# A change to a kernel

A Trainium2 kernel in raw Bass. Each change is traced through the code before it is run; then its result is given, and at the end why.

## The inputs

From the reference program:

~~~python
D_MODEL = 1024
BATCH = 1
SEQ = 512
DEPTH = 1
DEC_BATCH = 8
DEC_SEQ = 1
PAST_LEN = 4096
PAGE_SIZE = 128
MLSTM_HEADS = 4
MLSTM_WIDTH = D_MODEL
MLSTM_HEAD_DIM = MLSTM_WIDTH // MLSTM_HEADS
CHUNK = 128
S5_WIDTH = D_MODEL // 2
S5_GROUP = 16
S5_GROUPS = S5_WIDTH // S5_GROUP
S5_STATE = 64
D_FF = -(-(8 * D_MODEL) // (3 * 256)) * 256
P_TOTAL = 4 * MLSTM_WIDTH + 2 * MLSTM_HEADS + S5_WIDTH + 2 * D_MODEL
EPS = 1e-6
kernel_name = "mlstm_s5_gated_hybrid_step"
~~~

The reference program's inputs, by name, type and shape:

~~~text
x_prompt: float32 [1, 512, 1024]
x_sample: float32 [8, 1, 1024]
state_mlstm_C: float32 [1, 8, 4, 256, 256]
state_mlstm_n: float32 [1, 8, 4, 256]
state_mlstm_m: float32 [1, 8, 4]
state_s5_re: float32 [1, 8, 32, 64]
state_s5_im: float32 [1, 8, 32, 64]
norm_mix_g: float32 [1, 1024]
w_in: float32 [1, 1024, 6664]
b_in: float32 [1, 6664]
mlstm_norm_g: float32 [1, 1024]
w_a: float32 [1, 1024, 1024]
s5_A_re: float32 [1, 32, 64]
s5_A_im: float32 [1, 32, 64]
s5_log_dt: float32 [1, 32]
s5_B_re: float32 [1, 32, 64, 16]
s5_B_im: float32 [1, 32, 64, 16]
s5_C_re: float32 [1, 32, 16, 64]
s5_C_im: float32 [1, 32, 16, 64]
s5_D: float32 [1, 512]
w_glu: float32 [1, 512, 512]
b_glu: float32 [1, 512]
w_b: float32 [1, 512, 1024]
w_out: float32 [1, 1024, 1024]
norm_ffn_g: float32 [1, 1024]
w_ff1: float32 [1, 1024, 2816]
w_ff3: float32 [1, 1024, 2816]
w_ff2: float32 [1, 2816, 1024]
norm_final_g: float32 [1024]
~~~

## The kernel

This version passes the check below. Parts that the changes do not touch are left out, as marked.

~~~python
from contextlib import ExitStack
import concourse.bass as bass
from concourse import mybir
F32 = mybir.dt.float32
F32R = mybir.dt.float32r
ALU = mybir.AluOpType
ACT = mybir.ActivationFunctionType
P = 128
D = 1024
KC = D // P
SEQ, NS = 512, 8
T = SEQ + NS
HALVES = ((0, 256), (256, 264))
H, DH = 4, 256
NE = DH // P
SC = SEQ // P
# ... lines 17 to 23 left out
RING = 3
EPS = 1e-6
N_GATES = 0
N_MIX = 1
PER_HEAD = 9
# ... lines 29 to 67 left out
    def plus(self, k):
        return At(self.static + k, self.coef, self.i)
# ... lines 70 to 87 left out
        self.eng, self.sem, self.n, self.base, self.coef, self.i = eng, sem, 0, 0, 0, None
# ... lines 89 to 93 left out
    def add(self, ins):
        ins.then_inc(self.sem, 1)
        self.n += 1
    def settle(self):
        self.eng.wait_ge(self.sem, self.n if self.i is None else self.coef * self.i + self.n)
    def do(self, ins):
        self.add(ins)
        self.settle()
def build(nc, wst, xt, small, apar, vbias, c0, y_o, cp_o, mp_o, s5p_o, cs_o, ns_o, ms_o, s5s_o):
    v_scr = nc.dram_tensor("v_scratch", (NS, DH), F32, kind="Internal").ap()
    mb_scr = nc.dram_tensor("max_scratch", (H, 2, SEQ), F32, kind="Internal").ap()
    ha_scr = nc.dram_tensor("heads_scratch", (P, KC - NE, T), F32, kind="Internal").ap()
    ctx = ExitStack()
    with ctx:
        def sem(name):
            return ctx.enter_context(nc.semaphore(name))
        cursor = [-(-nc.sbuf_base // 64) * 64]
        def sb(name, shape, dt=F32, at=None, pad=0):
            n = 4
            for d in shape[1:]:
                n *= d
            if at is not None:
                assert at + n <= nc.sbuf_usable_end
                return nc.alloc_sbuf_tensor_at(name, shape, dt, offset=at)
            t = nc.alloc_sbuf_tensor_at(name, shape, dt, offset=cursor[0])
            cursor[0] += -(-(n + pad) // 64) * 64
            return t
# ... lines 121 to 143 left out
        MB = sb("max_rows", [P, 2, SEQ])
# ... lines 145 to 150 left out
        S = sb("s5_state", [P, 2, PAIRS, NCOL])
# ... lines 152 to 155 left out
        vS = sb("v_samples", [P, DH], pad=1536)
        s5p = sb("s5_prompt_out", [P, 2, 16])
        at_wt = cursor[0]
        Wt = sb("attn_weights", [P, SC, SEQ])
        KS = sb("k_scaled", [P, SC, DH])
        V = sb("V", [P, SC, DH + 1], pad=256)
        assert cursor[0] - at_wt >= 4 * KC * T
# ... lines 163 to 171 stand in the diff
        spl = sb("sample_small", [P, 5, NE * NS])
        st = sb("s5_sample_tmp", [P, 2, 2 * PAIRS * NS])
        wk4 = sb("wk_columns", [P, SC])
        m_out = sb("m_out", [H, 1 + NS])
        dn = sb("den_columns", [P, SC])
        sq4 = sb("square_sums", [P, SC])
        a_tile = sb("abar_tile", [P, 2, 3, 64 + PAIRS])
        at_cs = cursor[0]
        CS = sb("c_samples", [P, NS, NE, DH])
# ... lines 181 to 185 left out
        vB = sb("v_spread", [P, NS, DH], at=at_wt)
        def tokens_of(h):
            flat = BA[:].rearrange("p k c n -> p (k c n)") if h == H - 1 else kT[:].rearrange("p e t -> p (e t)")[:, 0:SC * DH]
            return flat.rearrange("p (i e) -> p i e", i=SC)
# ... lines 190 to 197 left out
        def hpv(name):
            return hp[:, :, HP[name][0]:HP[name][1]]
        ident = smv("ident")
# ... lines 201 to 205 left out
        gt = [sb(f"gate_tmp{k}", [H, T], at=at_wt + 4 * T * k) for k in range(5)]
# ... lines 207 to 209 left out
        par = sb("a_params", [P, 3, 272], at=at_os)
        tp = [sb(f"s5_setup{k}", [P, 272], at=at_os + 3328 + 1088 * k) for k in range(7)]
        tb = [sb(f"bbar_tmp{k}", [P, 512], at=at_ba + 2048 * k) for k in range(4)]
        tb2 = [sb(f"bbar_tmp_b{k}", [P, 512], at=at_vb + 2048 * k) for k in range(4)]
        sel = sb("sel_rows", [H, H, P], at=at_wt + 4 * T * 5 + 2048)
        r24 = sb("sample_gates", [H, 24], at=at_wt + 4 * T * 5 + 4096)
        av = gt[2][:, 0:SEQ]
# ... lines 217 to 247 left out
        G = ctx.enter_context(nc.psum_tensor("G", [P, 4, 512], F32))
        Q = ctx.enter_context(nc.psum_tensor("Q", [P, 4, 512], F32))
        A, B = 0, 2
        def gate_tile(g, m):
            return SG[:, 2 * m + g, :] if m < 2 else (t1, t2)[g][:]
        def gate_pair(g, m):
            return B if g == 0 or m >= 3 else A
        def mix_pair(g, m):
            return A if g == 1 or m >= 3 else B
# ... lines 257 to 260 left out
        unit_done = sem("unit_done")
# ... lines 262 to 264 left out
        consts, rows_in, fexp, fln, gates_ready = sem("consts"), sem("rows_in"), sem("fexp"), sem("fln"), sem("gates_ready")
        r24_raw, r24_ready, cols_done, cols_used = sem("r24_raw"), sem("r24_ready"), sem("cols_done"), sem("cols_used")
        s5_dt, s5_arg, s5_mag, s5_ang, s5_trig = sem("s5_dt"), sem("s5_arg"), sem("s5_mag"), sem("s5_ang"), sem("s5_trig")
        s5_den, s5_rden, s5_params = sem("s5_den"), sem("s5_rden"), sem("s5_params")
        pow_ready, f_ready, bbar_ready = sem("pow_ready"), sem("f_ready"), sem("bbar_ready")
        dve_own, act_own, pool_own = sem("dve_own"), sem("act_own"), sem("pool_own")
        u_ready, k0_ready, k1_ready, q0_ready, q1_ready = (sem(n) for n in ("u_ready", "k0_ready", "k1_ready", "q0_ready", "q1_ready"))
        built_ba, baq_act, uq_ready = sem("built_ba"), sem("baq_act"), sem("uq_ready")
        built, ca_built, ca_ready = sem("built"), sem("ca_built"), sem("ca_ready")
        conv_done, conv_used = sem("conv_done"), sem("conv_used")
        x_done = sem("x_done")
# ... lines 276 to 282 stand in the diff
        squared, norm_root, hn_ready, ht_done = sem("squared"), sem("norm_root"), sem("hn_ready"), sem("ht_done")
        kt_done, ks_ready, c_done, co_ready = sem("kt_done"), sem("ks_ready"), sem("c_done"), sem("co_ready")
        y_done, y_raw, ys_ready = sem("y_done"), sem("y_raw"), sem("ys_ready")
        c_in, vs_out, vb_spread, c_scaled, c_new = sem("c_in"), sem("vs_out"), sem("vb_spread"), sem("c_scaled"), sem("c_new")
# ... lines 287 to 301 left out
        def bcast(ap, axis, shape):
            return ap.unsqueeze(axis).broadcast_to(shape)
# ... lines 304 to 326 left out
        def _(act):
# ... lines 328 to 332 left out
            def after(n):
                act.wait_ge(unit_done, n.val(1, 1))
# ... lines 335 to 339 left out
            for k in range(KC):
                act.wait_ge(x_in[k // 2], 16)
                act.activation(x_sq[:, k, :], X[:, k, :], ACT.Square).then_inc(sq_ready, 1)
                if k == 1:
                    act.wait_ge(par_in, 16)
                    act.activation(par[:, 2, :], par[:, 2, :], ACT.Exp).then_inc(s5_dt, 1)
            act.wait_ge(s5_arg, 1)
            act.activation(tp[0][:], tp[0][:], ACT.Exp).then_inc(s5_mag, 1)
# ... lines 348 to 351 left out
            for half, (c0_, w) in enumerate(HALVES):
                act.wait_ge(sq_summed, half + 1)
                act.activation(rx[:, c0_:c0_ + w], Q[:, 2 + half, 0:w], ACT.Sqrt, bias=eps[:, 0:1], scale=1.0 / D).then_inc(rx_root, 1)
# ... lines 355 to 357 left out
            for half, (c0_, w) in enumerate(HALVES):
                for k in range(KC):
                    act.wait_ge(xg_ready, KC * half + k + 1)
                    copy(HH[:, k, c0_:c0_ + w], xg[k % 2][:, c0_:c0_ + w]).then_inc(hh_ready, 1)
                if half == 0:
                    act.wait_ge(s5_ang, 1)
                    act.activation(tp[4][:], tp[1][:], ACT.Sin).then_inc(s5_trig, 1)
                    act.activation(tp[5][:], tp[3][:], ACT.Sin, bias=half_pi[:, 0:1], scale=-1.0).then_inc(s5_trig, 1)
# ... lines 366 to 369 left out
            for half in range(2):
                act.activation(ub[:, 32 * half:32 * half + 32, :], G[:, B + half, 0:256].rearrange("p (b t) -> p b t", t=L),
                               ACT.Identity, bias=par_of(0, "bias")[:, 0:1])
            act.activation(YS[:, 0, SEQ:T], G[:, B + 1, 256:264], ACT.Identity, bias=par_of(0, "bias")[:, 0:1]).then_inc(u_ready, 1)
            after(At(2))
            act.wait_ge(rows_in, 1)
            act.activation(gt[2][:], gt[2][:], ACT.Exp, scale=-1.0).then_inc(fexp, 1)
            act.wait_ge(fexp, 1)
            act.activation(gt[2][:], gt[2][:], ACT.Ln, bias=1.0).then_inc(fln, 1)
            def take_q(e):
                lo, hi = (G[:, B, 0:256], G[:, B + 1, 0:264]) if e == 0 else (Q[:, 0, 0:256], Q[:, 1, 0:264])
                bias = par_of(0, "bias")[:, 3 + e:4 + e]
                act.wait_ge(unit_done, N_MIX + 4 + e)
                act.activation(qT[:, e, 0:256], lo, ACT.Identity, bias=bias)
                act.activation(qT[:, e, 256:T], hi, ACT.Identity, bias=bias).then_inc((q0_ready, q1_ready)[e], 1)
            after(At(N_MIX + 2))
            after(At(N_MIX + 3))
# ... lines 387 to 397 stand in the diff
                    act.wait_ge(mix_raw, m)
                t, pair, bias = gate_tile(g, m), gate_pair(g, m), b_merge[:, 2 * m + g:2 * m + g + 1]
                act.activation(t[:, 0:256], G[:, pair, 0:256], ACT.Sigmoid, bias=bias)
                act.activation(t[:, 256:T], G[:, pair + 1, 0:264], ACT.Sigmoid, bias=bias).then_inc(gate_ready, 1)
                high(At(gate_at(g, m) + RING))
            def glu(m):
                if m % 2 == 1:
                    after(At(AT_GLU + m // 2))
                else:
                    act.wait_ge(glu_sig, m // 2 + 1)
# ... lines 408 to 413 stand in the diff
            def body(h):
                n = At(N_MIX + PER_HEAD * h)
                def spread(q):
                    for jj in range(PAIRS):
                        for g in range(2):
                            last = copy(BAQ[32 * q:32 * q + 32, jj, :, :, 64 * g:64 * g + 64], step_rows(jj, q),
                                        scale=parity[32 * jj:32 * jj + 32, g:g + 1])
                    return last
                def pad_ca():
                    act.wait_ge(ca_built, h + 1)
                    for g in range(2):
                        r = slice(64 * g, 64 * g + 64)
# ... lines 426 to 428 left out
                def scale_cs():
                    act.wait_ge(c_in, 16 * h + 16)
                    for b in range(NS):
                        last = copy(CS[:, b, :, :], CS[:, b, :, :], scale=par_of(h, "samp")[:, b:b + 1])
                    last.then_inc(c_scaled, 1)
                if h >= 1:
                    act.wait_ge(built_ba, h + 1)
                    act.wait_ge(x_done, h)
# ... lines 437 to 442 stand in the diff
                else:
                    act.wait_ge(ha_ready, h)
                    act.wait_ge(mb_in, 16 * h)
                if h == 0:
                    act.activation(hpv("ecol"), hpv("ecol"), ACT.Exp, scale=-1.0).then_inc(ecol_ready, 1)
                for j in range(SC):
# ... lines 449 to 460 stand in the diff
                    act.wait_ge(vs_out, 16 * h + 16)
                    act.wait_ge(num_done, h + 1)
                    act.dma_start(vB[:].rearrange("p b e -> p (b e)"), v_scr.rearrange("b e -> (b e)").partition_broadcast(P)).then_inc(vb_spread, 16)
                if h == 0:
                    scale_cs()
                act.wait_ge(unit_done, n.val(1, 8))
                act.activation(oS[:, 0, 0:256], G[:, B, 0:256], ACT.Sigmoid, bias=par_of(h, "bias")[:, 5:6])
                act.activation(oS[:, 0, 256:T], G[:, B + 1, 0:264], ACT.Sigmoid, bias=par_of(h, "bias")[:, 5:6]).then_inc(o0_ready, 1)
                high(n.plus(7 + RING))
                if h == 0:
                    act.wait_ge(built_ba, 1)
                    act.wait_ge(bbar_ready, 1)
                    spread(0)
                    spread(1).then_inc(baq_act, 1)
# ... lines 475 to 482 left out
                for j in range(SC):
                    last = copy(KS[:, j, :], G[:, B + j // 2, 256 * (j % 2):256 * (j % 2) + 256], scale=wk4[:, j:j + 1])
                last.then_inc(ks_ready, 1)
                act.wait_ge(unit_done, n.val(1, 9))
                act.activation(oS[:, 1, 0:256], G[:, A, 0:256], ACT.Sigmoid, bias=par_of(h, "bias")[:, 6:7])
                act.activation(oS[:, 1, 256:T], G[:, A + 1, 0:264], ACT.Sigmoid, bias=par_of(h, "bias")[:, 6:7]).then_inc(o1_ready, 1)
# ... lines 489 to 499 left out
                for d in range(NE):
                    last = copy(CO[:, d, :], G[:, A + d, 0:DH + 1])
                last.then_inc(co_ready, 1)
                act.wait_ge(conv_done, h + 1)
                for jj in range(PAIRS):
                    for q in range(4):
                        last = copy(KZ[32 * q:32 * q + 32, jj, q:L, :],
                                    Q[32 * jj:32 * jj + 32, 3, 0:32 * (L - q)].rearrange("p (d c) -> p d c", c=32))
                last.then_inc(conv_used, 1)
                def root_of_norm():
                    act.wait_ge(squared, h + 1)
                    act.activation(sq4[:], sq4[:], ACT.Sqrt, bias=eps[:, 0:1], scale=1.0 / DH).then_inc(norm_root, 1)
                act.wait_ge(num_used, h + 1)
                for i in range(SC):
# ... lines 514 to 524 left out
                copy(emt[:], Q[:, 2, :]).then_inc(r_ready, 1)
# ... lines 526 to 541 left out
                act.activation(rs, Q[:, 2, 0:NS], ACT.Sqrt, bias=eps[:, 0:1], scale=1.0 / DH).then_inc(rms_root, 1)
                if h == H - 1:
                    root_of_norm()
                elif h >= 1:
# ... lines 546 to 551 stand in the diff
            act.wait_ge(small_out, 80)
            act.wait_ge(ha_in, 16)
            for k in range(KC - NE):
# ... lines 555 to 588 left out
            act.activation(fr[:, 0:256], Q[:, 2, 0:256], ACT.Sqrt, bias=eps[:, 0:1], scale=1.0 / D)
            act.activation(fr[:, 256:T], Q[:, 3, 0:264], ACT.Sqrt, bias=eps[:, 0:1], scale=1.0 / D).then_inc(fr_root, 1)
# ... lines 591 to 606 left out
            act.activation(fr[:, 256:T], Q[:, 3, 0:264], ACT.Sqrt, bias=eps[:, 0:1], scale=1.0 / D).then_inc(fin_root, 1)
# ... lines 608 to 612 left out
        def _(pool):
# ... lines 614 to 617 left out
            def add(o, a, b):
                own.do(tt(o, a, b, ALU.add))
# ... lines 620 to 640 left out
            def form_f():
# ... lines 642 to 651 left out
                tt(t[2], t[5], t[2], ALU.mult).then_inc(f_ready, 1)
                pool.wait_ge(f_ready, 1)
# ... lines 654 to 739 left out
            def spread_uq(h):
                pool.wait_ge(u_ready, h + 1)
                ut = YS[:, h, 0:SEQ].rearrange("p (h q b) -> p h q b", h=2, q=4)
                for jj in range(PAIRS):
                    r = slice(32 * jj, 32 * jj + 32)
# ... lines 745 to 750 left out
                pool.wait_ge(uq_ready, h + 1)
            guards = [0]
            def guard(s, value):
# ... lines 754 to 761 stand in the diff
                guard(exp_ready, h + 1)
                for j in range(SC):
# ... lines 764 to 768 left out
                if h < H - 1:
                    pool.dma_start(MB[:, 0, :], mb_scr[h + 1, 0].partition_broadcast(P)).then_inc(mb_in, 16)
            def body(h):
# ... lines 772 to 775 left out
                    pool.wait_ge(conv_done, h)
                build_bp(h)
# ... lines 778 to 785 stand in the diff
                    build_ba(h + 1)
                    pool.wait_ge(built_ba, h + 2)
                    pool.wait_ge(ca_ready, h + 1)
                    build_ca(h + 1)
                guard(co_ready, h + 1)
                pool.dma_start(cp_o[h:h + 1].rearrange("a p n -> (a p) n"), CO[:].rearrange("p a b -> p (a b)")).then_inc(co_out, 16)
                guard(c_new, h + 1)
                guard(smp_done, h + 1)
                pool.dma_start(cs_o[h:h + 1].rearrange("a p n -> (a p) n"), CS[:].rearrange("p a b c -> p (a b c)")).then_inc(cs_out, 16)
                if h < H - 1:
                    guard(cs_out, 16 * h + 16)
                    load_cs(h + 1)
                    pool.wait_ge(uq_used, h + 1)
                    spread_uq(h + 1)
# ... lines 800 to 806 stand in the diff
            mul(t[6], ai, ai)
            tt(t[2], t[2], t[6], ALU.add).then_inc(s5_den, 1)
# ... lines 809 to 819 left out
            guard(qn_ready, H)
# ... lines 821 to 823 left out
            guard(s5s_ready, H)
            pool.dma_start(s5s_o, s0).then_inc(small_out, 16)
            guard(scanned, H)
            pool.dma_start(s5p_o, s5p[:]).then_inc(small_out, 16)
            guard(ha_out, 16 * (H - 1))
            guard(cs_out, 16 * H)
            pool.dma_start(HAf[:], ha_scr).then_inc(ha_in, 16)
            guard(co_out, 16 * H).then_inc(stores_done, 1)
# ... lines 832 to 835 left out
        def _(dve):
            own = Order(dve, dve_own)
            tt, ts, stt = dve.tensor_tensor, dve.tensor_scalar, dve.scalar_tensor_tensor
            def low(n):
                dve.wait_ge(w_hi, n.val(1, 1))
                tt(WL[n.slot()][:], raw[n.slot()][:], WH[n.slot()][:].bitcast(F32), ALU.subtract).then_inc(w_lo, 1)
            def done(n):
                dve.wait_ge(unit_done, n.val(1, 1))
# ... lines 844 to 847 left out
            def take_u(h):
                n = At(N_MIX + PER_HEAD * h)
                done(n)
# ... lines 851 to 854 left out
                ts(YS[:, h, SEQ:T], G[:, B + 1, 256:264], par_of(h, "bias")[:, 0:1], None, ALU.add).then_inc(u_ready, 1)
                low(n.plus(RING))
            def k_or_q(h, j):
                n = At(N_MIX + PER_HEAD * h)
                dst, e, pair, ready = ((kT, 0, A, k0_ready), (kT, 1, B, k1_ready), (qT, 0, A, q0_ready), (qT, 1, B, q1_ready))[j]
                src = G
                if h == 0:
                    src, pair = Q, 2 * j
                done(n.plus(1 + j))
                bias = par_of(h, "bias")[:, 1 + j:2 + j]
# ... lines 865 to 901 left out
            def invert(half):
                c0_, w = HALVES[half]
                dve.wait_ge(rx_root, half + 1)
                own.do(dve.reciprocal(rx[:, c0_:c0_ + w], rx[:, c0_:c0_ + w]))
            def h_low(i):
                k, (c0_, w) = i % KC, HALVES[i // KC]
                dve.wait_ge(hh_ready, i + 1)
                tt(HL[:, k, c0_:c0_ + w], xg[k % 2][:, c0_:c0_ + w], HH[:, k, c0_:c0_ + w].bitcast(F32), ALU.subtract).then_inc(hl_ready, 1)
            invert(0)
            dve.wait_ge(gb_in, 16)
            for i in range(2 * KC):
# ... lines 913 to 921 left out
                stt(xg[k % 2][:, c0_:c0_ + w], X[:, k, c0_:c0_ + w], g_mix[:, k:k + 1], rx[:, c0_:c0_ + w], ALU.mult, ALU.mult).then_inc(xg_ready, 1)
# ... lines 923 to 943 left out
            low(At(N_MIX + RING))
# ... lines 945 to 947 left out
            done(At(0))
            bg = smv("b_gate")
            ig, fg, ab, lf, cum, mx = gt[0], gt[1], gt[2], gt[3], gt[4], gt[1]
            for c0_, w in HALVES:
                bank = A + (c0_ > 0)
                own.add(ts(ig[:, c0_:c0_ + w], G[0:4, bank, 0:w], bg[0:4, 0:1], None, ALU.add))
                own.add(ts(fg[:, c0_:c0_ + w], G[32:36, bank, 0:w], bg[32:36, 1:2], None, ALU.add))
# ... lines 955 to 959 left out
            low(At(N_MIX + 3 + RING))
            dve.wait_ge(fln, 1)
            own.do(tt(lf[:], lf[:], gt[2][:], ALU.subtract))
            own.do(dve.tensor_tensor_scan(cum[:, 0:SEQ], on4[:, 0:SEQ], lf[:, 0:SEQ], 0.0, ALU.mult, ALU.add))
            own.do(tt(av, ig[:, 0:SEQ], cum[:, 0:SEQ], ALU.subtract))
            own.do(dve.tensor_tensor_scan(mx[:, 0:SEQ], av, av, 0.0, ALU.max, ALU.max))
            own.add(dve.tensor_copy(MB[32:36, 0, :], mx[:, 0:SEQ]))
            own.do(tt(cum[:, 0:SEQ], cum[:, 0:SEQ], mx[:, 0:SEQ], ALU.add))
            own.add(dve.tensor_copy(m_out[:, 0:1], cum[:, SEQ - 1:SEQ]))
            own.do(tt(r24[:, 0:8], lf[:, SEQ:T], smv("m0")[0:4, :], ALU.add))
            own.do(tt(m_out[:, 1:1 + NS], r24[:, 0:8], ig[:, SEQ:T], ALU.max))
            own.add(tt(r24[:, 8:16], ig[:, SEQ:T], m_out[:, 1:1 + NS], ALU.subtract))
            own.add(ts(r24[:, 16:24], m_out[:, 1:1 + NS], -1.0, None, ALU.mult))
            own.do(tt(r24[:, 0:8], r24[:, 0:8], m_out[:, 1:1 + NS], ALU.subtract))
            own.do(dve.tensor_copy(sel[:], bcast(ident[0:H, 0:H], 2, [H, H, P])))
            credit(r24_raw)
            low(At(N_MIX + 4 + RING))
            dve.wait_ge(f_ready, 1)
# ... lines 978 to 980 left out
            fre, fim = (bcast(x[:, 256:272], 2, [P, 16, 32]) for x in (tp[6], tp[2]))
# ... lines 982 to 984 left out
            own.do(tt(v3(tb2[3][:]), v3(br), fim, ALU.mult))
            own.add(tt(br, tb2[0][:], tb2[1][:], ALU.subtract))
            tt(bi, tb2[2][:], tb2[3][:], ALU.add).then_inc(bbar_ready, 1)
            own.settle()
            dve.wait_ge(cols_done, 1)
            own.add(dve.tensor_copy(hpv("ecol").rearrange("p h j -> p j h"), G[:, B + 1, 32:32 + SC * H].rearrange("p (j h) -> p j h", h=H)))
            own.add(dve.tensor_copy(hpv("acol").rearrange("p h j -> p j h"), G[:, B + 1, 0:SC * H].rearrange("p (j h) -> p j h", h=H)))
            own.do(dve.tensor_copy(hpv("samp"), G[:, B + 1, 64:64 + 24 * H].rearrange("p (h n) -> p h n", n=24)))
            dve.memset(V[:, :, DH:DH + 1], 1.0).then_inc(gates_ready, 1)
            dve.wait_ge(gates_ready, 1)
            def y_low(m):
                dve.wait_ge(yh_ready, m + 1)
                tt(YL[:, m, :], YS[:, m, :], YH[:, m, :].bitcast(F32), ALU.subtract).then_inc(yl_ready, 1)
            def body(h):
                n = At(N_MIX + PER_HEAD * h)
                samp = par_of(h, "samp")
                kw, t8, qn, de, rc = (spl[:, x, :].rearrange("p (d b) -> p d b", d=NE) for x in range(5))
# ... lines 1002 to 1018 stand in the diff
                dve.wait_ge(scores_done, h + 1)
                for j in range(SC):
                    w = SEQ - P * j
                    q_bank, q_off = (j, 0) if j < 2 else (2, 256 * (j - 2))
                    last = tt(Wt[:, j, P * j:SEQ], Q[:, q_bank, q_off:q_off + w], Wt[:, j, P * j:SEQ], ALU.mult)
# ... lines 1024 to 1029 stand in the diff
                own.do(tt(n_i, t8, kw, ALU.add))
                tt(qn, n_i, qT[:, :, SEQ:T], ALU.mult).then_inc(qn_ready, 1)
                if h == 0:
# ... lines 1033 to 1039 left out
                done(n.plus(7))
                low(n.plus(7 + RING))
                dve.wait_ge(num_done, h + 1)
                own.do(dve.tensor_copy(dn[:], Q[:, :, DH]))
# ... lines 1044 to 1046 left out
                own.do(tt(dn[:], dn[:], par_of(h, "ecol"), ALU.max))
# ... lines 1048 to 1050 left out
                if h == H - 1:
                    dve.wait_ge(baq_act, H)
                for i in range(SC):
                    last = ts(HT[:, i, :], Q[:, i, 0:DH], dn[:, i:i + 1], None, ALU.mult)
                    if i < SC - 1:
                        own.add(last)
                last.then_inc(num_used, 1)
                def scale_tokens():
                    dve.wait_ge(norm_root, h + 1)
                    own.do(dve.reciprocal(sq4[:], sq4[:]))
                    for i in range(SC):
                        last = ts(HT[:, i, :], HT[:, i, :], sq4[:, i:i + 1], None, ALU.mult)
                        if i < SC - 1:
                            own.add(last)
                    last.then_inc(hn_ready, 1)
                def take_tokens():
# ... lines 1067 to 1070 left out
                    for e in range(NE):
                        own.add(stt(HO[:, e, 0:SEQ], Q[:, norm_bank(h, e), :], par_of(h, "norm_g")[:, e:e + 1], oS[:, e, 0:SEQ], ALU.mult, ALU.mult))
# ... lines 1073 to 1199 left out
            for m in range(KC):
                for g in range(2):
                    t, pair = gate_tile(g, m), mix_pair(g, m)
# ... lines 1203 to 1208 left out
                    tt(t[:, 256:T], t[:, 256:T], G[:, pair + 1, 0:264], ALU.mult).then_inc(mix_used, 1)
# ... lines 1210 to 1221 left out
            for m, n in steps(dve, KC, 1, 3, N_OUT):
                done(n)
                mm = bass.ds(m.val(), 1)
                bank = 2 * ((m.static + 1) % 3)
                src = [(G if bank < 4 else Q)[:, (bank + h) % 4:(bank + h) % 4 + 1, 0:w] for h, (_, w) in enumerate(HALVES)]
                tt(X1[:, mm, 0:256], X1[:, mm, 0:256], src[0], ALU.add).then_inc(x1_half, 1)
                tt(X1[:, mm, 256:T], X1[:, mm, 256:T], src[1], ALU.add).then_inc(x1_ready, 1)
                dve.wait_ge(xfl_ready, m.val(1, 1))
                dve.tensor_copy(cur_b[:, 0:1], g_ffn[:, mm]).then_inc(curb, 1)
# ... lines 1231 to 1233 left out
                ts(xs[0][:], X1[:, mm, :].squeeze(1), cur_b[:, 0:1], None, ALU.mult).then_inc(xs_ready, 1)
# ... lines 1235 to 1239 left out
                tt(HL[:, mm, :], xs[0][:].unsqueeze(1), HH[:, mm, :].bitcast(F32), ALU.subtract).then_inc(xfl_ready, 1)
# ... lines 1241 to 1246 left out
            for f, n in steps(dve, F_TILES, 2, 3, N_FF):
# ... lines 1248 to 1250 left out
                tt(ff_a[0][:, 256:T], G[:, A + 1, 0:264], fr[:, 256:T], ALU.mult).then_inc(ffa_ready, 1)
# ... lines 1252 to 1265 left out
            for m, n in steps(dve, KC, 3, 2, N_DOWN, loops=3):
# ... lines 1267 to 1271 left out
                mm = bass.ds(m.val(), 1)
                pair = A if m.static % 2 == 0 else B
                tt(X1[:, mm, 0:256], X1[:, mm, 0:256], G[:, pair:pair + 1, 0:256], ALU.add).then_inc(x1_half, 1)
                tt(X1[:, mm, 256:T], X1[:, mm, 256:T], G[:, pair + 1:pair + 2, 0:264], ALU.add).then_inc(x2_ready, 1)
# ... lines 1276 to 1284 left out
        def _(pe):
            mm = pe.matmul
            def tiles(pair):
                t = G if pair < 4 else Q
                return [t[:, pair % 4, 0:256], t[:, pair % 4 + 1, 0:264]]
# ... lines 1290 to 1300 left out
            def unit(n, hi, lo, pair, cols=range(KC), **kw):
                pe.wait_ge(w_lo, n.val(1, 1))
                last = product(n.slot(), hi, lo, tiles(pair), cols, **kw)
                last.then_inc(unit_done, 1)
            for p in range(4):
                pe.wait_ge(sq_added, p + 1)
                for half, (c0_, w) in enumerate(HALVES):
                    last = mm(Q[:, 2 + half, 0:w], ones[:], x_sq[:, 2 * p, c0_:c0_ + w], start=p == 0, stop=p == 3)
                    if p == 3:
                        last.then_inc(sq_summed, 1)
            for half, (c0_, w) in enumerate(HALVES):
                c = slice(c0_, c0_ + w)
                for k in range(KC):
                    pe.wait_ge(hl_ready, KC * half + k + 1)
                    if half == 0 and k == 0:
                        pe.wait_ge(w_lo, 1)
                    wc = slice(P * k, P * k + 64)
                    for t, (wt, h) in enumerate(((WH, HH), (WH, HL), (WL, HH))):
                        last = mm(G[0:64, A + half, 0:w], wt[0][:, wc], h[:, k, c], start=k == 0 and t == 0, stop=k == KC - 1 and t == 2)
                    for u, out in ((1, G[:, B + half, 0:w]),) + (((2, Q[:, half, 0:w]),) if half == 0 else ()):
                        if half == 0 and k == 0:
                            pe.wait_ge(w_hi, u + 1)
                        for t, h in enumerate((HH, HL)):
                            mm(out, WH[u][:, P * k:P * k + P], h[:, k, c], start=k == 0 and t == 0, stop=False)
                if half == 1:
                    last.then_inc(unit_done, 1)
                pe.wait_ge(w_lo, 2)
                for k in range(KC):
                    last = mm(G[:, B + half, 0:w], WL[1][:, P * k:P * k + P], HH[:, k, c], start=False, stop=k == KC - 1)
                if half == 1:
                    last.then_inc(unit_done, 1)
                    for k in range(KC):
                        for t, h in enumerate((HH, HL)):
                            mm(Q[:, 1, 0:w], WH[2][:, P * k:P * k + P], h[:, k, c], start=k == 0 and t == 0, stop=False)
                pe.wait_ge(w_lo, 3)
                for k in range(KC):
                    last = mm(Q[:, half, 0:w], WL[2][:, P * k:P * k + P], HH[:, k, c], start=False, stop=k == KC - 1)
            last.then_inc(unit_done, 1)
            unit(At(N_MIX + 2), HH, HL, 6)
            pe.wait_ge(u_ready, 1)
            unit(At(N_MIX + 3), HH, HL, B)
            pe.wait_ge(k0_ready, 1)
            unit(At(N_MIX + 4), HH, HL, 4)
            def gate_columns():
                pe.wait_ge(r24_raw, 1)
                for j in range(SC):
                    pe.transpose(G[:, B + 1, H * j:H * j + H], av[:, P * j:P * j + P], ident[0:H, 0:H])
                    pe.transpose(G[:, B + 1, 32 + H * j:32 + H * j + H], gt[4][:, P * j:P * j + P], ident[0:H, 0:H])
                pe.wait_ge(r24_ready, 1)
                for h in range(H):
                    last = mm(G[:, B + 1, 64 + 24 * h:64 + 24 * h + 24], sel[:, h, :], r24[:], start=True, stop=True)
                last.then_inc(cols_done, 1)
            def glu(m):
                n = At(AT_GLU + m // 2)
                pe.wait_ge(w_lo, n.val(1, 1))
                pe.wait_ge(yl_ready, 4)
                if m < 2:
                    pe.wait_ge(gate_ready, 4 + m)
                else:
# ... lines 1360 to 1374 stand in the diff
                    for half in range(1 + t // 4):
                        for jj in range(PAIRS):
                            last = mm(Q[32 * jj:32 * jj + 32, 3, NB * t:NB * t + NB], KZ[:, jj, t - 4 * half, :],
                                      UQ[:, jj, half, 0:NB], start=t == 0, stop=False, skip_group_check=True)
                last.then_inc(uq_used, 1)
            def y_scan(h):
                pe.wait_ge(scanned, h + 1)
                for t in range(L):
                    for c in range(2):
                        for jj in range(PAIRS):
                            last = mm(Q[32 * jj:32 * jj + 32, 3, NB * t:NB * t + NB], CA[:, t + 1, c, 32 * jj:32 * jj + 32],
                                      S[:, c, jj, 0:NB], start=False, stop=t == L - 1 and c == 1, skip_group_check=True)
                last.then_inc(y_done, 1)
            def body(h):
                n = At(N_MIX + PER_HEAD * h)
                pe.wait_ge(w_lo, n.val(1, 7))
                if h == 0:
# ... lines 1392 to 1404 stand in the diff
                    pe.wait_ge(q1_ready, 1)
                else:
                    pe.wait_ge(rms_root, h)
                for j in range(SC):
                    q_bank, q_off = (j, 0) if j < 2 else (2, 256 * (j - 2))
                    for e in range(NE):
# ... lines 1411 to 1423 stand in the diff
                last.then_inc(num_done, 1)
                pe.wait_ge(o0_ready, h + 1)
                for j in range(SC):
                    for e in range(NE):
                        last = pe.transpose(G[:, B + j // 2, 256 * (j % 2) + P * e:256 * (j % 2) + P * e + P],
                                            kT[:, e, P * j:P * j + P], ident)
                last.then_inc(kt_done, 1)
                unit(n.plus(8), HH, HL, A)
                def kernels_and_steps():
# ... lines 1433 to 1435 left out
                    for jj in range(PAIRS):
                        for c in range(2):
                            last = mm(Q[32 * jj:32 * jj + 32, 3, 0:256], BPs[:, c, 32 * jj:32 * jj + 32],
# ... lines 1439 to 1442 left out
                    pe.wait_ge(baq_act, h + 1)
                    pe.wait_ge(baq_dve, 1)
                    for jj in range(PAIRS):
                        for c in range(2):
                            bank, at = B + jj // 2, 144 * (jj % 2) + 72 * c
                            for half, w in ((1, NB + NS), (0, NB)):
                                for r in range(0, P, 32):
                                    last = mm(G[r:r + 32, bank, at:at + w], BAQ[:, jj, c, 1 - half, r:r + 32], UQ[:, jj, half, 0:w],
                                              start=half == 1, stop=half == 0)
                    last.then_inc(x_done, 1)
                def c_prompt():
                    pe.wait_ge(ks_ready, h + 1)
                    pe.wait_ge(o1_ready, h + 1)
                    for d in range(NE):
                        for j in range(SC):
                            last = mm(G[:, A + d, 0:DH + 1], KS[:, j, P * d:P * d + P], V[:, j, :], start=j == 0, stop=j == SC - 1)
# ... lines 1459 to 1561 left out
            for f, n in steps(pe, F_TILES, 2, 3, N_FF, peel=1):
                if f.i is None and f.static == 0:
# ... lines 1564 to 1567 left out
                    mm(Q[:, 3, 0:264], ones[:], facc[:, 256:T], start=True, stop=True).then_inc(fsq_summed, 1)
# ... lines 1569 to 1584 left out
            mm(Q[:, 3, 0:264], ones[:], facc[:, 256:T], start=True, stop=True).then_inc(fsq_summed, 1)
def kernel(**inputs):
# ... lines 1587 to 1679 left out
    vbias = np.ascontiguousarray(b_in[2 * D:3 * D].reshape(H, DH))
# ... lines 1681 to 1700 left out
~~~

## The check

Each version is built for the chip and then run in the instruction-level simulator with its race detector on. The run must end, and the outputs must be finite and agree with the reference within bounds. A version can fail by a data race, a semaphore race, a deadlock, NaN or inf, wrong values, a read of memory that it has not written, or a refusal by the build. The simulator fills memory that was never written with NaN and refuses most reads of bytes that still belong to an earlier tile.

## Change 1, to the kernel above

~~~diff
--- before.py
+++ after.py
@@ -163,9 +163,10 @@
         at_kt = cursor[0]
         kT = sb("kT", [P, NE, T])
         qT = sb("qT", [P, NE, T])
-        vb = sb("v_bias", [P, DH])
+        vb = sb("v_bias", [P, H, NE])
         at_os = cursor[0]
         oS = sb("o_gate", [P, NE, T])
+        vT = sb("v_features", [P, NE, T], at=at_os)
         HO = sb("head_h", [P, NE, T])
         emt = sb("exp_minus_m", [P, SEQ])
         CO = sb("c_prompt_out", [P, NE, DH + 1])
@@ -276,7 +277,8 @@
         x_used = sem("x_used")
         scanned = sem("scanned")
         mb_out, mb_first, mb_in, exp_ready, w_ready = (sem(n) for n in ("mb_out", "mb_first", "mb_in", "exp_ready", "w_ready"))
-        vb_in, v_ready = sem("vb_in"), sem("v_ready")
+        vb_in, v0_done, v0_ready, v1_ready, v_turned, v_ready = (
+            sem(n) for n in ("vb_in", "v0_done", "v0_ready", "v1_ready", "v_turned", "v_ready"))
         scores_done, s_ready, ecol_ready = sem("scores_done"), sem("s_ready"), sem("ecol_ready")
         o0_ready, o1_ready = sem("o0_ready"), sem("o1_ready")
         num_done, num_used, qn_ready = sem("num_done"), sem("num_used"), sem("qn_ready")
@@ -387,11 +389,6 @@
             take_q(0)
             after(At(N_MIX + 4))
             take_q(1)
-            act.wait_ge(r24_raw, 1)
-            act.dma_start(mb_scr[:, 0, :], MB[32:32 + H, 0, :]).then_inc(mb_out, 16)
-            act.activation(r24[:], r24[:], ACT.Exp).then_inc(r24_ready, 1)
-            act.wait_ge(mb_out, 16)
-            act.dma_start(MB[:, 0, :], mb_scr[0, 0].partition_broadcast(P)).then_inc(mb_first, 16)
             def gate(g, m):
                 act.wait_ge(unit_done, gate_at(g, m) + 1)
                 if m >= 3:
@@ -408,6 +405,17 @@
                 pair = A if m % 2 == 0 else B
                 act.activation(sg[:, m, 0:256], G[:, pair, 0:256], ACT.Sigmoid, bias=b_glu[:, m:m + 1])
                 act.activation(sg[:, m, 256:T], G[:, pair + 1, 0:264], ACT.Sigmoid, bias=b_glu[:, m:m + 1]).then_inc(y2_raw, 1)
+            def take_v(h, e):
+                if e == 0:
+                    act.wait_ge(v0_done, h + 1)
+                else:
+                    act.wait_ge(unit_done, N_MIX + PER_HEAD * h + 7)
+                if h == 0 and e == 0:
+                    act.wait_ge(vb_in, 16 * H)
+                    act.wait_ge(f_ready, 1)
+                pair = A if e == 0 else B
+                act.activation(vT[:, e, 0:256], G[:, pair, 0:256], ACT.Identity, bias=vb[:, h, e:e + 1])
+                act.activation(vT[:, e, 256:T], G[:, pair + 1, 0:264], ACT.Identity, bias=vb[:, h, e:e + 1]).then_inc((v0_ready, v1_ready)[e], 1)
             def gelu(h):
                 act.wait_ge(y_raw, h + 1)
                 act.activation(YS[:, h, :], YS[:, h, :], ACT.Gelu_apprx_tanh).then_inc(ys_ready, 1)
@@ -437,6 +445,7 @@
                     spread(0)
                     spread(1)
                 if h == 0:
+                    take_v(0, 1)
                     act.wait_ge(gates_ready, 1)
                     act.wait_ge(packed, 1)
                     act.wait_ge(mb_first, 16)
@@ -449,12 +458,13 @@
                     last = act.activation(Wt[:, j, P * j:SEQ], MB[:, 0, P * j:SEQ], ACT.Exp,
                                           bias=par_of(h, "acol")[:, j:j + 1], scale=-1.0)
                 last.then_inc(exp_ready, 1)
+                if h >= 1:
+                    take_v(h, 0)
+                    spread(2)
+                    spread(3).then_inc(baq_act, 1)
+                    take_v(h, 1)
                 after(n.plus(5))
-                if h >= 1:
-                    spread(2)
                 after(n.plus(6))
-                if h >= 1:
-                    spread(3).then_inc(baq_act, 1)
                 act.wait_ge(v_ready, h + 1)
                 act.dma_start(v_scr, vS[P - NS:P, :]).then_inc(vs_out, 16)
                 def spread_samples():
@@ -546,6 +556,12 @@
                     gelu(h - 1)
                 if h < H - 1:
                     after(n.plus(13))
+            take_v(0, 0)
+            act.wait_ge(r24_raw, 1)
+            act.dma_start(mb_scr[:, 0, :], MB[32:32 + H, 0, :]).then_inc(mb_out, 16)
+            act.activation(r24[:], r24[:], ACT.Exp).then_inc(r24_ready, 1)
+            act.wait_ge(mb_out, 16)
+            act.dma_start(MB[:, 0, :], mb_scr[0, 0].partition_broadcast(P)).then_inc(mb_first, 16)
             for h in range(H):
                 body(h)
             gate(1, 1)
@@ -754,8 +770,6 @@
                 g = guards[0] = guards[0] + 1
                 pool.wait_ge(s, value)
                 return tt(junk_p[:, g:g + 1], junk_p[:, 0:1], junk_p[:, 0:1], ALU.mult)
-            def load_vb(h):
-                pool.dma_start(vb[:], vbias[h:h + 1].rearrange("a n -> (a n)").partition_broadcast(P)).then_inc(vb_in, 16)
             def load_cs(h):
                 pool.dma_start(CS[:].rearrange("p a b c -> p (a b c)"), c0[h:h + 1].rearrange("a p n -> (a p) n")).then_inc(c_in, 16)
             def mask(h):
@@ -778,8 +792,6 @@
                 if h == 0:
                     scan_powers()
                 if h < H - 1:
-                    guard(v_ready, h + 1)
-                    load_vb(h + 1)
                     pool.wait_ge(baq_act, h + 1)
                     pool.wait_ge(baq_dve, 1)
                     take_powers(h + 1)
@@ -800,7 +812,9 @@
                     guard(ha_ready, h + 1)
                     pool.dma_start(ha_scr[:, 2 * h:2 * h + 2, :], HO[:]).then_inc(ha_out, 16)
             p0, p1 = pt[0][:], pt[1][:]
-            load_vb(0)
+            with nc.allow_non_contiguous_dma(reason="value bias per feature"):
+                for h in range(H):
+                    pool.dma_start(vb[:, h, :], vbias[h].rearrange("(e p) -> p e", p=P)).then_inc(vb_in, 16)
             guard(xg_ready, 2 * KC)
             load_cs(0)
             mul(t[2], ar, ar)
@@ -1002,17 +1016,9 @@
                 def take_y(g):
                     dve.wait_ge(y_done, g + 1)
                     stt(YS[:, g, 0:SEQ], YS[:, g, 0:SEQ], par_of(g, "skip"), Q[:, 3, :], ALU.mult, ALU.add).then_inc(y_raw, 1)
+                low(n.plus(5 + RING))
                 if h >= 1:
                     take_y(h - 1)
-                dve.wait_ge(vb_in, 16 * h + 16)
-                if h >= 1:
-                    dve.wait_ge(vs_out, 16 * h)
-                done(n.plus(6))
-                for half in range(2):
-                    own.add(tt(V[:, 2 * half:2 * half + 2, 0:DH], G[:, A + half, :].rearrange("p (j e) -> p j e", j=2),
-                               bcast(vb[:], 1, [P, 2, DH]), ALU.add))
-                tt(vS[:], G[:, B, 0:DH], vb[:], ALU.add).then_inc(v_ready, 1)
-                low(n.plus(5 + RING))
                 low(n.plus(6 + RING))
                 dve.wait_ge(w_ready, h + 1)
                 own.do(dve.tensor_copy(wk4[:], Wt[:, :, SEQ - 1]))
@@ -1024,6 +1030,12 @@
                     if j < SC - 1:
                         own.add(last)
                 last.then_inc(s_ready, 1)
+                dve.wait_ge(v_turned, h + 1)
+                if h >= 1:
+                    dve.wait_ge(vs_out, 16 * h)
+                for half in range(2):
+                    own.add(dve.tensor_copy(V[:, 2 * half:2 * half + 2, 0:DH], G[:, A + half, :].rearrange("p (j e) -> p j e", j=2)))
+                dve.tensor_copy(vS[96:P, :], Q[96:P, 3, 0:DH]).then_inc(v_ready, 1)
                 own.add(tt(kw, kT[:, :, SEQ:T], bcast(samp[:, 8:16], 1, [P, NE, NS]), ALU.mult))
                 n_i = n0[:, h, :, :]
                 own.do(tt(t8, n_i, bcast(samp[:, 0:8], 1, [P, NE, NS]), ALU.mult))
@@ -1360,15 +1372,26 @@
                     pe.wait_ge(y2_raw, m - 1)
                 product(n.slot(), YH, YL, tiles(A if m % 2 == 0 else B), range(4), w0=4 * (m % 2)).then_inc(
                     glu_sig if m % 2 == 0 else unit_done, 1)
-            def v_tile(n, tile):
-                cols = slice(P * tile, P * tile + P) if tile < 4 else slice(T - P, T)
-                out = G[:, A + tile // 2, 256 * (tile % 2):256 * (tile % 2) + 256] if tile < 4 else G[:, B, 0:256]
+            def v_unit(n, e):
                 for k in range(KC):
                     sl = n.plus(5 + k // 4).slot()
-                    wc = slice(256 * (k % 4), 256 * (k % 4) + 256)
+                    wc = slice(256 * (k % 4) + P * e, 256 * (k % 4) + P * e + P)
                     for t, (w, h) in enumerate(((WH, HH), (WH, HL), (WL, HH))):
-                        last = mm(out, h[:, k, cols], w[sl][:, wc], start=k == 0 and t == 0, stop=k == KC - 1 and t == 2)
+                        for o, (c0_, width) in zip(tiles(A if e == 0 else B), HALVES):
+                            last = mm(o, w[sl][:, wc], h[:, k, c0_:c0_ + width], start=k == 0 and t == 0, stop=k == KC - 1 and t == 2)
                 return last
+            def turn_v(h):
+                pe.wait_ge(v0_ready, h + 1)
+                pe.wait_ge(v1_ready, h + 1)
+                for i in range(SC):
+                    for e in range(NE):
+                        at = 256 * (i % 2) + P * e
+                        pe.transpose(G[:, A + i // 2, at:at + P], vT[:, e, P * i:P * i + P], ident)
+                if h >= 1:
+                    pe.wait_ge(y_raw, h)
+                for e in range(NE):
+                    last = pe.transpose(Q[:, 3, P * e:P * e + P], vT[:, e, T - P:T], ident)
+                last.then_inc(v_turned, 1)
             def conv(h):
                 pe.wait_ge(conv_used, h + 1)
                 for t in range(L):
@@ -1392,13 +1415,11 @@
                     pe.wait_ge(rows_in, 1)
                 else:
                     pe.wait_ge(q0_ready, h + 1)
-                for tile in range(5):
-                    if tile == 3 and h >= 1:
-                        y_scan(h - 1)
-                    if tile == 4:
-                        pe.wait_ge(q0_ready if h == 0 else q1_ready, h + 1)
-                    last = v_tile(n, tile)
-                last.then_inc(unit_done, 2)
+                v_unit(n, 0).then_inc(v0_done, 1)
+                pe.wait_ge(q0_ready if h == 0 else q1_ready, h + 1)
+                v_unit(n, 1).then_inc(unit_done, 2)
+                if h >= 1:
+                    y_scan(h - 1)
                 pe.wait_ge(k1_ready, h + 1)
                 if h == 0:
                     gate_columns()
@@ -1411,13 +1432,12 @@
                         last = mm(Q[:, q_bank, q_off:q_off + SEQ - P * j], kT[:, e, P * j:P * j + P], qT[:, e, P * j:SEQ],
                                   start=e == 0, stop=e == NE - 1)
                 last.then_inc(scores_done, 1)
-                pe.wait_ge(v_ready, h + 1)
+                turn_v(h)
                 if h == 0:
                     pe.wait_ge(gates_ready, 1)
                 unit(n.plus(7), HH, HL, B)
                 pe.wait_ge(s_ready, h + 1)
-                if h >= 1:
-                    pe.wait_ge(y_raw, h)
+                pe.wait_ge(v_ready, h + 1)
                 for i in range(SC):
                     for j in range(i + 1):
                         last = mm(Q[:, i, 0:DH + 1], Wt[:, j, P * i:P * i + P], V[:, j, :], start=j == 0, stop=j == i)
~~~

### Trace

1. The hunks, in the order of the diff.
 - Buffers: `vb` becomes `[P, H, NE]` (32 bytes per partition, was 1024). `vT [P, NE, T]` (4160 bytes) is laid at `at_os`, over `oS`, `par` and `tp[0]`.
 - Semaphores: `v0_done`, `v0_ready`, `v1_ready`, `v_turned` are added.
 - ACT prologue: the `r24`/`MB` block moves after a new `take_v(0, 0)`. New `take_v` copies G pair A or B into `vT` with bias.
 - ACT body: `take_v(0, 1)` leads the h == 0 branch. For h >= 1, `take_v(h, 0)`, both spreads and `take_v(h, 1)` follow `exp_ready`.
 - Pool: `load_vb` per head and its guard go; four DMAs into `vb[:, h, :]` come.
 - DVE: `low(n.plus(5 + RING))` moves ahead of `take_y`. V is copied from G after `v_turned`, and `vS[96:P]` from Q bank 3.
 - PE: `v_unit` replaces `v_tile`; `turn_v` transposes back; `y_scan(h - 1)` follows both units; the `v_ready` and `y_raw` waits move.

2. `vb`: four DMAs add 16 each, so `vb_in` ends at 64 = 16*H, the value in `take_v`. The tile is loaded once and never rewritten. `vbias` is (4, 256), so `"(e p) -> p e"` gives [128, 2], equal to `vb[:, h, :]`. The element-strided read is wrapped in the non-contiguous allowance. Closed.

3. `vT` bytes: `par` takes 0..3264 from `at_os`, `tp[0]` 3328..4416, and `vT` 0..4160. Is setup data still live? `take_v(0, 0)` waits `f_ready`, incremented by `tt(t[2], t[5], t[2], ALU.mult)`. The printed later readers use `tp[6]` (from 9856) and `tp[2]` (from 5504), clear of `vT`. Some Pool lines after that are left out, so only the printed accesses close. On later heads ACT waits `ha_ready, h` before `take_v(h, 0)`; its producer is left out. `oS` e = 0 is overwritten after `unit_done >= n.val(1, 8)`, a unit that PE issues after the `turn_v` transposes, and matmuls complete in program order according to the Trainium skill's page "TensorE: Matmul & The Clock Gate". Closed as far as printed.

4. PE counts at h = 0: N_MIX = 1, so n = 1. Before the body, units 0 to 5 give `unit_done` = 6. `v_unit(n, 0).then_inc(v0_done, 1)` gives 1, and `v_unit(n, 1).then_inc(unit_done, 2)` gives 8. `take_v(0, 1)` waits `1 + 0 + 7 = 8`. The count agrees. At h = 1 the wait is 17 = 8 + 9, one more period of PER_HEAD.

5. PSUM before `v_unit` at h = 0: e = 0 writes G banks 0 and 1 after `rows_in`, the release of the gate rows. e = 1 writes banks 2 and 3 at columns 0..256 and 0..264, after `q0_ready` from `take_q(0)`, which read B and B + 1. Each bank holds one accumulation group, with 24 matmuls (8 k by 3 products), `start` only on the first. Closed.

6. The next PE lines at h = 0 are:
 `v_unit(n, 1).then_inc(unit_done, 2)`
 `pe.wait_ge(k1_ready, h + 1)`
 `gate_columns()`
 and inside: `pe.wait_ge(r24_raw, 1)`, then `pe.transpose(G[:, B + 1, H * j:H * j + H], ...)` for j = 0..3 and the same at `32 + H * j`. These write bank 3, columns 0..16 and 32..48, on all 128 partitions. Formerly tile 4 used only `G[:, B, 0:256]`, bank 2, so bank 3 was free. Now bank 3 holds the e = 1 result for tokens 256..519, and `take_v(0, 1)` reads `G[:, pair + 1, 0:264]` = `G[:, 3, 0:264]`. Is that read ordered before the transposes?

7. Test each wait. `k1_ready` comes from DVE for unit 3, in Q banks 2 and 3; it does not depend on V. `r24_raw` is credited by DVE after `own.do(dve.tensor_copy(sel[:], ...))`; its ACT input is `fln`, issued before `take_q`. Neither follows `take_v(0, 1)`. The only wait naming that read's completion is `pe.wait_ge(v1_ready, h + 1)` in `turn_v`, which PE reaches after `gate_columns` and the scores.

8. Could the later wait in `gate_columns`, `pe.wait_ge(r24_ready, 1)`, order it? The eight transposes precede that wait. ACT also increments `r24_ready` in the prologue, with `act.activation(r24[:], r24[:], ACT.Exp)`, before `body(0)` where `take_v(0, 1)` stands. So even the four `sel` matmuls into bank 3 columns 64..160 are not ordered after the read.

9. From the other side, ACT must pass `act.wait_ge(mb_out, 16)` after a DMA round trip, then enter the body and wait for `unit_done` 8. That count rises only when `v_unit(n, 1)` completes, and the transposes follow immediately in PE's queue once `k1_ready` and `r24_raw` hold. No edge returns from ACT to PE. The write and the read share bank 3 in every quadrant with nothing between them, which is also the two-engine bank collision of the Trainium skill's PSUM page. If PE wins, `vT[:, 1, 256:]` takes gate values at tokens 256..271, 288..303 and 320..415. This follows to a failure.

10. Reverse hazard: DVE reads the columns after `cols_done`, with no later write until unit 8, which follows `gates_ready`. That part is sound.

11. `turn_v`: it waits both `v*_ready`, then writes banks A and A + 1 in blocks of 128 columns. At h >= 1 `y_raw >= h` guards Q bank 3. At h = 0 Q bank 3 last held k1, released by `k1_ready`; the scores use Q banks 0, 1 and 2. DVE copies after `v_turned`, and PE's numerators into Q bank 3 wait `v_ready`. Closed.

12. `vS[96:P, :]` from `Q[96:P, 3, 0:DH]`: a start at a quadrant, float32, one PSUM input, legal. The DMA reads only rows 120..127, and token T - P + 120 = 512 is the first sample. Its previous use is guarded by `vs_out >= 16 * h`. Closed.

13. Deadlock at h >= 1: PE runs both units, then `y_scan`. DVE's `low(n.plus(8))` needs a `w_hi` that ACT issues after `take_v(h, 1)`, which needs only the V units and the earlier spreads. DVE then runs `take_y`, and `turn_v` receives `y_raw`. ACT's `take_v(h, 0)` needs `v0_done`, before any PE wait on it. No cycle appears in the printed lines.

14. Weighing: the shapes, counts, biases and the later transposes hold. The fault found is the unordered reuse of G bank 3 at h = 0 by `gate_columns` against `take_v(0, 1)`. It is missing an order on every schedule and is met in the first head, before any value reaches an output. The likely report is a data race in PSUM; wrong values would be its consequence.

Verdict before the run: it fails with a data race (chance of passing: 3 in 100).

### Result

The version failed with a data race.

~~~text
PsumBankConflict: PSUM bank conflict (core 0): Activation READ(G) and the earlier PE WRITE(G) both use PSUM bank 3, partitions 0-31, and nothing orders them: the earlier instruction is PE instruction #404 and engine Activation is only synchronized with PE instructions through #392.
Prior Instruction I-4123 :  PE Matmult out=[dt.float32@G_set+1672:[[2048, 128], [1, 24]]] in=[dt.float32@sample_gates_137_set:[[24, 4], [1, 24]], dt.float32@sel_rows_136_set+384:[[512, 4], [1, 128]]] start_tensor_calc=True stop_tensor_calc=True tile_size=(32, 128) tile_position=(0, 0)  update:S[cols_done]++1
Current Instruction I-390 : ACT Activation out=[dt.float32@v_features_95_set+776:[[1040, 128], [1, 264]]] in=[dt.float32@G_set+1536:[[2048, 128], [1, 264]], dt.float32@v_bias_93_set+1:[[8, 128], [1, 1]], 1, 0] func=ActivationFunctionType.Identity  update:S[v1_ready]++1
~~~

## Trying a fix

Steps 6 to 9 found it: Activation I-390 reads G bank 3 (+1536) in `take_v(0, 1)`, while PE #404, the last `sel` matmul at +1672, is unordered. PE needs `v1_ready` before the first transpose, since waiting beside `sel` would leave eight transposes exposed.

~~~diff
--- before.py
+++ after.py
@@ -1423,4 +1423,5 @@
                 pe.wait_ge(k1_ready, h + 1)
                 if h == 0:
+                    pe.wait_ge(v1_ready, 1)
                     gate_columns()
                     pe.wait_ge(q1_ready, 1)
~~~

`v1_ready` reaches 1 when `take_v(0, 1)` completes, so both transposes and `sel` matmuls follow its read. ACT gets there from `v0_done`, `r24_raw`, `mb_out` and `unit_done` 8, none of which needs `gate_columns`, so no printed cycle appears. Later heads write no gate columns. The remaining risk is a hidden second fault: setup data under `vT`, or a left-out overlay that relied on the old size of `vb`. Chance of passing: 80 in 100.

The patched version passed the check.

The run confirms that `pe.wait_ge(v1_ready, 1)` cures the reported race and that no deadlock follows in the simulator; the patched version was not run on a chip. PE no longer overlaps `gate_columns` with ACT's `mb_out` round trip and `take_v(0, 1)`. The forecast's list of what ACT needs omits `vb_in` and `f_ready`. The lines behind `f_ready` are partly left out, but the passing run shows that neither depends on `gate_columns`. Moving the columns to Q bank 3 would not be enough by itself: `turn_v` writes that bank before PE waits for `gates_ready`, so that wait would have to come first.

## Why change 1 failed

The deciding rule, from the Trainium skill's PSUM page, is that two engines using one bank and quadrant need an order, even at disjoint columns.

In the passing kernel tile 4 used only `G[:, B, 0:256]`, so the V product left bank 3 alone, and `q0_ready` had already covered the last read of it, by `take_q(0)`.

A chip would be exposed too: overlap raises `PSUM_COLLISION`, and PE going first overwrites V values (not run).

The trace in hindsight. Steps 6 to 8 decided it. Step 9 is false in "No edge returns from ACT to PE": `r24_ready` and `v1_ready` are such edges, the first incremented before the read, the second awaited after the writes. The finding stands. Step 3 rested on left-out Pool lines and on the left-out producer of `ha_ready`; step 13 rested on the left-out rest of `after`. Step 13 is also too narrow in "needs only the V units and the earlier spreads": for h >= 1 ACT's queue reaches `take_v(h, 1)` only after its waits on `ha_ready` and `mb_in` as well. The patched version passes with the `vT` placement, the counts and ACT's wait order unchanged, which settles those doubts for the simulator only.

To carry over. When a producer's PSUM output grows into a further bank, or its reader moves to another engine, check that each later access by another engine to the same bank and quadrant is ordered after the new read, directly or through a chain of waits. A wait on the reader's engine for something that it finished before the read does not give that order.
